# A change to a kernel

A Trainium2 kernel in Tile for eight cores. Each change is traced through the code before it is run; then its result is given, and at the end why.

## The inputs

From the reference program:

~~~python
D_MODEL = 2048
BATCH = 1
SEQ = 256
DEPTH = 1
MIX_WIDTH = D_MODEL
CHUNK = 128
SGU_HEADS = 8
SGU_WIDTH = MIX_WIDTH // 2
SGU_HEAD_DIM = SGU_WIDTH // SGU_HEADS
RET_HEADS = 8
RET_WIDTH = MIX_WIDTH - SGU_WIDTH
RET_HEAD_DIM = RET_WIDTH // RET_HEADS
IN_WIDTH = 2 * SGU_WIDTH + 4 * RET_WIDTH
D_FF = ((8 * D_MODEL // 3 + 255) // 256) * 256
ROPE_BASE = 10000.0
EPS = 1e-6
kernel_name = "hybrid_sgu_retention_block"
_first_inputs = setup_float32
_narrow_inputs = setup_float32
_drawn_inputs = setup_float32
def setup_float32(seed: int = 0) -> dict:
    key = jax.random.key(0)
    ks = jax.random.split(key, 18)
    f = jnp.float32
    n = lambda k, shape, s: jax.random.normal(k, shape, f) * s
    return {
        "x": jax.random.normal(ks[0], (BATCH, SEQ, D_MODEL), f),
        "norm1_g": 1.0 + n(ks[1], (DEPTH, D_MODEL), 0.02),
        "w_in": n(ks[2], (DEPTH, D_MODEL, IN_WIDTH), D_MODEL ** -0.5),
        "sgu_ln_g": 1.0 + n(ks[3], (DEPTH, SGU_HEADS, SGU_HEAD_DIM), 0.02),
        "sgu_ln_b": n(ks[4], (DEPTH, SGU_HEADS, SGU_HEAD_DIM), 0.02),
        "w_spatial": n(ks[5], (DEPTH, SGU_HEADS, CHUNK, CHUNK), CHUNK ** -0.5),
        "b_spatial": 1.0 + n(ks[6], (DEPTH, SGU_HEADS, CHUNK), 0.02),
        "ret_gn_g": 1.0 + n(ks[7], (DEPTH, RET_HEADS, RET_HEAD_DIM), 0.02),
        "ret_gn_b": n(ks[8], (DEPTH, RET_HEADS, RET_HEAD_DIM), 0.02),
        "w_out": n(ks[9], (DEPTH, MIX_WIDTH, D_MODEL), MIX_WIDTH ** -0.5),
        "norm2_g": 1.0 + n(ks[10], (DEPTH, D_MODEL), 0.02),
        "w_gate": n(ks[11], (DEPTH, D_MODEL, D_FF), D_MODEL ** -0.5),
        "w_up": n(ks[12], (DEPTH, D_MODEL, D_FF), D_MODEL ** -0.5),
        "w_down": n(ks[13], (DEPTH, D_FF, D_MODEL), D_FF ** -0.5),
        "final_norm_g": 1.0 + n(ks[14], (D_MODEL,), 0.02),
    }
def setup_float32(seed=0):
    import zlib
    import numpy as np
    out = dict(_first_inputs(seed))
    spreads = {}
    factors = {'sgu_ln_g': 7.903,
     'sgu_ln_b': 7.821,
     'b_spatial': 5.05,
     'ret_gn_g': 8.0,
     'ret_gn_b': 8.0,
     'norm2_g': 5.061,
     'final_norm_g': 2.783}
    for name, (base, spread) in spreads.items():
        noise = np.random.default_rng([zlib.crc32(name.encode()), seed]).standard_normal(out[name].shape)
        drawn = base * np.exp(spread * noise) if base else spread * noise
        out[name] = __import__('jax').numpy.asarray(drawn.astype(out[name].dtype))
    for name, factor in factors.items():
        out[name] = (out[name] * factor).astype(out[name].dtype)
    return out
def setup_float32(seed=0):
    out = dict(_narrow_inputs(seed))
    wider = {'sgu_ln_g': 4.13,
     'sgu_ln_b': 4.11,
     'b_spatial': 3.97,
     'ret_gn_g': 4.27,
     'ret_gn_b': 4.52,
     'final_norm_g': 3.13}
    for name, times in wider.items():
        mean = out[name].mean()
        out[name] = (mean + times * (out[name] - mean)).astype(out[name].dtype)
    return out
def setup_float32(seed=0):
    import zlib
    import numpy as np
    out = dict(_drawn_inputs(seed))
    spreads = {}
    factors = {}
    for name, (base, spread) in spreads.items():
        noise = np.random.default_rng([zlib.crc32(name.encode()), seed]).standard_normal(out[name].shape)
        drawn = base * np.exp(spread * noise) if base else spread * noise
        out[name] = __import__('jax').numpy.asarray(drawn.astype(out[name].dtype))
    for name, factor in factors.items():
        out[name] = (out[name] * factor).astype(out[name].dtype)
    return out
def setup_inputs():
    return {k: jnp.asarray(v).astype(jnp.bfloat16) for k, v in setup_float32(0).items()}
~~~

## The kernel

This version passes the check below.

~~~python
from contextlib import ExitStack
import numpy as np
import ml_dtypes
from concourse import mybir
import concourse.bass as bass
from concourse.replica_groups import get_cc_xor_peer_info
bf = mybir.dt.bfloat16
f32 = mybir.dt.float32
AF = mybir.ActivationFunctionType
OP = mybir.AluOpType
ET = mybir.EngineType
AX = mybir.AxisListType
ALL = ("core_a", "core_b", "hbm")
HEAD = ("core_b", "hbm", "core_a")
P = 128
EPS = 1e-6
D = 2048
FF = 704
def input_shard_spec():
    return {
        "x": (None, None, "core_a"),
        "norm1_g": (None, "core_a"),
        "w_in": (None, "core_a", None),
        "sgu_ln_g": (None, HEAD, None),
        "sgu_ln_b": (None, HEAD, None),
        "w_spatial": (None, HEAD, None, None),
        "b_spatial": (None, HEAD, None),
        "ret_gn_g": (None, HEAD, None),
        "ret_gn_b": (None, HEAD, None),
        "w_out": (None, None, ALL),
        "norm2_g": (None, ALL),
        "w_gate": (None, None, ALL),
        "w_up": (None, None, ALL),
        "w_down": (None, None, ALL),
        "final_norm_g": (ALL,),
    }
def _tables():
    b16 = ml_dtypes.bfloat16
    half = 64
    inv = 1.0 / (10000.0 ** (np.arange(half, dtype=np.float32) / half))
    ang = np.arange(256, dtype=np.float32)[:, None] * inv[None, :]
    cos, sin = np.cos(ang), np.sin(ang)
    rot = np.stack([cos, sin], 0).reshape(2, 2, 128, 64).transpose(2, 0, 1, 3).reshape(128, 256)
    heads = np.array([2 * (r % 4) + r // 4 for r in range(8)], dtype=np.float64)
    lg = np.log(1.0 - np.exp2(-5.0 - heads))
    j = np.arange(128)[:, None]
    i = np.arange(256)[None, :]
    dec = np.where(i >= j, np.exp((i - j)[None] * lg[:, None, None]), 0.0) * 128.0 ** -0.5
    return rot.astype(b16), dec.astype(b16)
def kernel(tc, ins, outs):
    nc = tc.nc
    sy, ac, ve, pe, gp = nc.sync, nc.scalar, nc.vector, nc.tensor, nc.gpsimd
    rot_np, dec_np = _tables()
    rot_d = nc.inline_tensor(rot_np, name="rot_tab")
    dec_d = nc.inline_tensor(dec_np, name="dec_tab")
    with ExitStack() as st:
        sb = st.enter_context(tc.sbuf_pool(name="sb", bufs=1))
        ps = st.enter_context(tc.tile_pool(name="ps", bufs=1, space=bass.MemoryType.PSUM))
        def T(name, shape, dt=bf):
            return sb.tile(shape, dt, name=name)
        def bank(name, b, shape, dt=f32):
            return ps.tile(shape, dt, name=name, tag=f"bank{b}", bufs=1)
        def T2(name, shape, dt=bf):
            return [T(f"{name}{t}", shape, dt) for t in range(2)]
        rec1 = T("rec1", [P, 516])
        rec2 = T2("rec2", [P, 256])
        rec3 = T2("rec3", [P, 256])
        yg = T2("yg", [P, 2, 8, P])
        xg = T2("xg", [P, 2, 8, P])
        xs = T2("xs", [P, 8, 1], f32)
        ag = [[T(f"ag{t}{i}", [P, 8, 256]) for i in range(3)] for t in range(2)]
        fin = [[T("fin00", [P, 8, 256])], [T(f"fin1{h}", [P, 8, P]) for h in range(2)]]
        fs2 = [[T(f"fs2{t}{h}", [P, 8, 1], f32) for h in range(t + 1)] for t in range(2)]
        shared = [rec1, *rec2, *rec3, *yg, *xg, *xs, *ag[0], *ag[1], *fin[0], *fin[1], *fs2[0], *fs2[1]]
        nsem = len(shared) + 4
        xt = T("xt", [P, 2, 1024])
        rows = T("rows", [8, P])
        sy.dma_start(out=xt[:, 0, :], in_=ins["x"][0, 0:P, :])
        ac.dma_start(out=rows[:], in_=ins["norm1_g"].rearrange("o (k p) -> (o k) p", p=P))
        ac.dma_start(out=xt[:, 1, :], in_=ins["x"][0, P:2 * P, :])
        ac.preload_act_table(AF.Silu)
        warm = T("warm", [P, 512])
        ve.memset(warm[:], 0.0)
        nhalf = T("nhalf", [P, 2], f32)
        ve.memset(nhalf[:], -0.5)
        eps = T("eps", [P, 1], f32)
        ve.memset(eps[:], EPS)
        ones = T("ones", [1, P])
        ve.memset(ones[:], 1.0)
        onesf = T("onesf", [P, P], f32)
        ve.memset(onesf[:], 1.0)
        act = [[T(f"act{t}{i}", [P, 256]) for i in range(3)] for t in range(2)]
        for t in range(2):
            ve.memset(act[t][2][64:P, P:256], 0.0)
        eye = T("eye", [P, P])
        tril = T("tril", [P, P])
        ve.memset(eye[:], 0.0)
        ve.memset(tril[:], 1.0)
        gp.affine_select(out=eye[:], in_=eye[:], compare_op=OP.not_equal, fill=1.0, base=0, pattern=[[-1, P]], channel_multiplier=1)
        gp.affine_select(out=tril[:], in_=tril[:], compare_op=OP.is_ge, fill=0.0, base=0, pattern=[[1, P]], channel_multiplier=-1)
        cc = st.enter_context(tc.collective(replica_groups=[list(range(8))], shared_outs=[s[:] for s in shared], sems=nsem))
        sem = iter(list(cc.sems))
        st.enter_context(tc.manual_schedule(engines={ET.PE, ET.Activation, ET.DVE, ET.SP, ET.Pool}))
        pid_v = ve.partition_id()
        aa = ve.snap(pid_v // 4)
        pid = sy.partition_id()
        jj = sy.snap(pid % 4)
        win = sb.tile([P, 6, 8, 256], bf, name="win", tag="win")
        wsrc = ins["w_in"].rearrange("o (k p) (g c) -> (o p) k g c", p=P, g=6)
        Q, K, VR, VS, G, U = 2, 3, 4, 1, 5, 0
        held = {}
        def after(event, dma):
            held.setdefault(event, []).append(dma)
        def happened(event, ins_):
            for d in held.pop(event, ()):
                tc.add_manual_dep(d.ins, ins_.ins.name, mybir.DependencyInfo(
                    mybir.DependencyClass.Sync, mybir.DependencyReason.SCHED_ONLY), reason=event)
        def load(out, in_):
            return sy.dma_start(out=out, in_=in_)
        def load_win(g, k0=0, k1=8):
            return load(win[:, g, k0:k1], wsrc[:, k0:k1, g, bass.ds(jj * 256, 256)])
        rotm = T("rotm", [P, 256])
        rot = rotm[:].rearrange("p (s t d) -> p s t d", s=2, t=2)
        dec = T("dec", [P, 256])
        ws_raw = T("ws_raw", [P, P])
        prm = T("prm", [1, 5, P])
        bcast = T("bcast", [P, 4, P])
        names = ("sgu_ln_g", "sgu_ln_b", "ret_gn_g", "ret_gn_b")
        bc = {n: bcast[:, i] for i, n in enumerate(names)}
        for i, n in enumerate(names + ("b_spatial",)):
            ac.dma_start(out=prm[:, i], in_=ins[n][0, 0:1, :])
        bsp = prm[:, 4]
        n2rows = T("n2rows", [2, P])
        ac.dma_start(out=n2rows[:], in_=ins["norm2_g"].rearrange("o (k p) -> (o k) p", p=P))
        wout = T("wout", [P, 16, 256])
        wo_src = ins["w_out"].rearrange("o (k p) c -> (o p) k c", p=P)
        xres = T("xres", [P, 2, 256])
        wgu = T("wgu", [P, 16, 2 * FF + 64])
        wg_src = ins["w_gate"].rearrange("o (k p) c -> (o p) k c", p=P)
        wu_src = ins["w_up"].rearrange("o (k p) c -> (o p) k c", p=P)
        wd = T("wd", [P, 6, 8, 256])
        gown = T("gown", [P, 256])
        korder = [0, 2, 1, 3] + list(range(4, 16))
        load_win(Q)
        load_win(K)
        load_win(VR)
        load(rotm[:], rot_d[:, :])
        load_win(VS)
        load_win(G, 0, 4)
        load(dec[:], dec_d[bass.ds(pid, 1), :, :].rearrange("o p i -> (o p) i"))
        after("k1", load_win(G, 4, 8))
        load_win(U)
        after("v0", load(ws_raw[:], ins["w_spatial"][0, 0]))
        for q in range(8):
            load(wout[:, 2 * q:2 * q + 2], wo_src[:, 2 * q:2 * q + 2])
        load(xres[:], ins["x"].rearrange("o (t p) c -> (o p) t c", p=P)[:, :, bass.ds(jj * 256, 256)])
        wgu_gate = {2: "u0", 4: "v1", 6: "y0", 12: "x01"}
        for i, k in enumerate(korder):
            for h, src in enumerate((wg_src, wu_src)):
                d = load(wgu[:, k, h * 768:h * 768 + FF], src[:, k, :])
                if 2 * i + h in wgu_gate:
                    after(wgu_gate[2 * i + h], d)
        wd_src = ins["w_down"].rearrange("o (r q) c -> (o q) r c", r=8)
        for f in range(6):
            n = 128 if f < 5 else 64
            d = load(wd[0:n, f], wd_src[f * P:f * P + n])
            if 2 <= f < 5:
                after(f"a0{f - 2}", d)
        load(gown[:], ins["final_norm_g"].rearrange("(o c) -> o c", o=1).to_broadcast([P, 256]))
        def rsqrt(out, in_):
            gp.tensor_tensor(out=out, in0=in_, in1=nhalf[:, 0:out.shape[1]], op=OP.pow)
        nwarm = [0]
        def keep_warm(b, n, w=512):
            nwarm[0] += 1
            a = bank(f"warm{nwarm[0]}", b, [P, 512])
            for _ in range(n):
                pe.matmul(a[:, 0:w], lhsT=warm[:, 0:P], rhs=warm[:, 0:w], start=True, stop=True)
        def swap(dst, pay):
            s = next(sem)
            for arm in tc.SwitchCoreId([ET.Pool], n=128):
                r = arm.logical % 8
                info = get_cc_xor_peer_info(arm.logical, 4, node_id_4=arm.node_id_4)
                cc.remote_dma(dst[:], pay[:, 1 - r // 4], remote_sem=s, pid=info.peer_pid,
                              routing_id=info.peer_routing_id, dma_engine_mask=info.peer_dma_mask)
                cc.wait_inc(s, bin(info.peer_dma_mask).count("1"), acquire=[dst[:]])
        def spread(dst, src, **kw):
            s = next(sem)
            inc = cc.remote_dma_broadcast_einops(dst, src, remote_sem=s, **kw)
            cc.wait_inc(s, inc, acquire=[dst])
        def mine(pay, at=0, n=256):
            return pay[:, bass.ds(aa, 1), at:at + n].rearrange("p o c -> p (o c)")
        keep_warm(7, 5)
        g1 = T("g1", [P, 8])
        prow = bank("prow", 4, [P, 8], bf)
        pe.transpose(out=prow[:], in_=rows[:], identity=eye[0:8, 0:8])
        ve.tensor_copy(out=g1[:], in_=prow[:])
        g2 = T("g2", [P, 2], f32)
        ssq = T("ssq", [P, 2], f32)
        xT = T2("xT", [P, 8, P])
        junk = T("junk", [P, 1024])
        for t in range(2):
            for h in range(2):
                px = bank(f"px{t}{h}", 2 * t + h, [P, 4, P], bf)
                for k in range(4):
                    pe.transpose(out=px[:, k], in_=xt[:, t, (4 * h + k) * P:(4 * h + k + 1) * P], identity=eye[:])
                ve.tensor_tensor(out=xT[t][:, 4 * h:4 * h + 4], in0=px[:],
                                 in1=g1[:, 4 * h:4 * h + 4].unsqueeze(2).to_broadcast([P, 4, P]), op=OP.mult)
            ac.activation(out=junk[:], in_=xt[:, t, :], func=AF.Square, accum_out=ssq[:, t:t + 1])
        pay1 = T("pay1", [P, 2, 516])
        pay2 = T2("pay2", [P, 2, 256])
        pay3 = T2("pay3", [P, 2, 256])
        hl = T("hl", [P, 4])
        ve.tensor_copy(out=hl[:, 0:2], in_=ssq[:])
        ve.tensor_tensor(out=hl[:, 2:4], in0=ssq[:], in1=hl[:, 0:2], op=OP.subtract)
        ve.tensor_copy(out=pay1[:, :, 512:516], in_=hl[:].unsqueeze(1).to_broadcast([P, 2, 4]))
        nproj = [0]
        def proj(g, t, pay, slot, between=None):
            a = bank(f"pj{g}{t}", nproj[0] % 4, [P, 256])
            nproj[0] += 1
            for k in range(8):
                if between is not None and k == 4:
                    between()
                pe.matmul(a[:], lhsT=xT[t][:, k], rhs=win[:, g, k, :], start=(k == 0), stop=(k == 7))
            o = pay[:, :, slot * P:(slot + 1) * P]
            i = a[:].rearrange("p (h c) -> p h c", h=2)
            return ac.copy(out=o, in_=i)
        rrs = T("rrs", [P, 2], f32)
        r2s = T("r2s", [P, 2], f32)
        tot = T("tot", [P, 2], f32)
        et = T("et", [P, 2], f32)
        rr = [rrs[:, t:t + 1] for t in range(2)]
        r2 = [r2s[:, t:t + 1] for t in range(2)]
        sqk = T2("sqk", [P, 2, P])
        t1_ = T2("t1_", [P, 2, P])
        t2_ = T2("t2_", [P, 2, P])
        qk = T2("qk", [P, 2, P])
        qkT = T2("qkT", [P, 2, P])
        sc = T2("sc", [P, 256])
        svv = T2("svv", [P, 2, P])
        on = T2("on", [P, P])
        sgu = T2("sgu", [P, 2, P])
        sl = T2("sl", [P, P])
        y = T2("y", [P, 2, P])
        yT = T2("yT", [P, 256])
        def rms_scale():
            ve.tensor_tensor(out=tot[:], in0=rec1[:, 512:514], in1=rec1[:, 514:516], op=OP.add)
            ve.tensor_tensor(out=tot[:], in0=tot[:], in1=ssq[:], op=OP.add)
            ve.tensor_scalar(out=tot[:], in0=tot[:], scalar1=1.0 / D, scalar2=EPS, op0=OP.mult, op1=OP.add)
            rsqrt(rrs[:], tot[:])
        def rms_more():
            ve.tensor_scalar(out=et[:], in0=tot[:], scalar1=EPS, scalar2=None, op0=OP.mult)
            ve.reciprocal(out=r2s[:], in_=tot[:])
        def rotary(t):
            ve.tensor_tensor(out=sqk[t][:].rearrange("p a c -> p (a c)"), in0=mine(pay1, t * 256, 256),
                             in1=rec1[:, t * 256:t * 256 + 256], op=OP.add)
            v = sqk[t][:].rearrange("p a (h d) -> p a h d", h=2)
            a, b, o = [z[:].rearrange("p a (h d) -> p a h d", h=2) for z in (t1_[t], t2_[t], qk[t])]
            ve.tensor_tensor(out=a, in0=v, in1=rot[:, 0, t].unsqueeze(1).unsqueeze(1).to_broadcast([P, 2, 2, 64]), op=OP.mult)
            ve.tensor_tensor(out=b, in0=v, in1=rot[:, 1, t].unsqueeze(1).unsqueeze(1).to_broadcast([P, 2, 2, 64]), op=OP.mult)
            ve.tensor_tensor(out=o[:, :, 0], in0=a[:, :, 0], in1=b[:, :, 1], op=OP.subtract)
            ve.tensor_tensor(out=o[:, :, 1], in0=a[:, :, 1], in1=b[:, :, 0], op=OP.add)
        def qk_transpose(t):
            pq = bank(f"pq{t}", 6, [P, 2, P], bf)
            for a in range(2):
                pe.transpose(out=pq[:, a], in_=qk[t][:, a], identity=eye[:])
            ac.copy(out=qkT[t][:], in_=pq[:])
        psc = {}
        def scores(t):
            p = bank(f"psc{t}", 7, [P, 256])
            for u in range(t + 1):
                pe.matmul(p[:, u * P:(u + 1) * P], lhsT=qkT[u][:, 1], rhs=qkT[t][:, 0], start=True, stop=True)
            for u in range(t + 1):
                i = ve.scalar_tensor_tensor(out=sc[t][:, u * P:(u + 1) * P], in0=p[:, u * P:(u + 1) * P], scalar=r2[u],
                                        in1=dec[:, (t - u) * P:(t - u + 1) * P], op0=OP.mult, op1=OP.mult)
            happened(f"sc{t}", i)
        po = {}
        def retain(t):
            po[t] = bank(f"po{t}", 4, [P, P])
            for u in range(t + 1):
                pe.matmul(po[t][:], lhsT=sc[t][:, u * P:(u + 1) * P], rhs=svv[u][:, 0], start=(u == 0), stop=(u == t))
        def values(t):
            ve.tensor_tensor(out=svv[t][:].rearrange("p a c -> p (a c)"), in0=mine(pay2[t]), in1=rec2[t][:], op=OP.add)
        mvs, kns = {}, {}
        def norm_stats(name, t, src):
            stt = T(f"{name}_st{t}", [P, 6], f32)
            mv = mvs[name, t] = T(f"{name}_mv{t}", [P, 2], f32)
            k = kns[name, t] = T(f"{name}_k{t}", [P, 1], f32)
            ve.bn_stats(out=stt[:], in_=src)
            ve.bn_aggr(out=mv[:], in_=stt[:])
            ve.tensor_tensor(out=mv[:, 1:2], in0=mv[:, 1:2], in1=et[:, t:t + 1], op=OP.add)
            rsqrt(k[:], mv[:, 1:2])
        vg = T2("vg", [P, P])
        mg = T2("mg", [P, P])
        wk = T2("wk", [P, P])
        og = T2("og", [P, P])
        def spatial_gain(t):
            ve.tensor_tensor(out=vg[t][:], in0=svv[t][:, 1], in1=bc["sgu_ln_g"], op=OP.mult)
            ve.tensor_scalar(out=mg[t][:], in0=bc["sgu_ln_g"], scalar1=mvs["ln", t][:, 0:1], scalar2=-1.0, op0=OP.mult, op1=OP.mult)
        def spatial_scale(t):
            ve.tensor_scalar(out=wk[t][:], in0=wsT[:], scalar1=kns["ln", t][:], scalar2=None, op0=OP.mult)
        pmx = {}
        def mix(t):
            pmx[t] = bank(f"pmx{t}", 5, [P, P])
            pe.matmul(pmx[t][:], lhsT=bsp, rhs=ones[:], start=True, stop=False)
            pe.matmul(pmx[t][:], lhsT=wsT[:], rhs=bc["sgu_ln_b"], start=False, stop=False)
            pe.matmul(pmx[t][:], lhsT=wk[t][:], rhs=mg[t][:], start=False, stop=False)
            pe.matmul(pmx[t][:], lhsT=wk[t][:], rhs=vg[t][:], start=False, stop=True)
        def group_gain(t):
            ve.scalar_tensor_tensor(out=og[t][:], in0=po[t][:], scalar=mvs["gn", t][:, 0:1], in1=bc["ret_gn_g"],
                                    op0=OP.subtract, op1=OP.mult)
        def group_scale(t):
            ve.scalar_tensor_tensor(out=on[t][:], in0=og[t][:], scalar=kns["gn", t][:], in1=bc["ret_gn_b"],
                                    op0=OP.mult, op1=OP.add)
        def gates(t):
            ve.tensor_tensor(out=sgu[t][:].rearrange("p a c -> p (a c)"), in0=mine(pay3[t]), in1=rec3[t][:], op=OP.add)
            ac.activation(out=sl[t][:], in_=sgu[t][:, 0], func=AF.Silu, scale=rr[t])
            ve.scalar_tensor_tensor(out=y[t][:, 0], in0=sgu[t][:, 1], scalar=rr[t], in1=pmx[t][:], op0=OP.mult, op1=OP.mult)
            ve.tensor_tensor(out=y[t][:, 1], in0=on[t][:], in1=sl[t][:], op=OP.mult)
        def gather_y(t):
            py = [bank(f"py{t}{a}", 6 + a, [P, P], bf) for a in range(2)]
            for a in range(2):
                pe.transpose(out=py[a][:], in_=y[t][:, a], identity=eye[:])
            ac.copy(out=yT[t][:, 0:P], in_=py[0][:])
            happened(f"y{t}", ve.tensor_copy(out=yT[t][:, P:256], in_=py[1][:]))
            for a in range(2):
                spread(yg[t][:, a], yT[t][:, a * P:(a + 1) * P], repeat="R p f -> S p R f")
        proj(Q, 0, pay1, 0)
        proj(Q, 1, pay1, 2)
        proj(K, 0, pay1, 1)
        happened("k1", proj(K, 1, pay1, 3))
        pn2 = bank("pn2", 5, [P, 2], bf)
        pe.transpose(out=pn2[:], in_=n2rows[:], identity=eye[0:2, 0:2])
        ve.tensor_copy(out=g2[:], in_=pn2[:])
        pbc = bank("pbc", 6, [P, 4, P])
        pe.matmul(pbc[:], lhsT=ones[:], rhs=prm[:, 0:4], start=True, stop=True)
        ac.copy(out=bcast[:], in_=pbc[:])
        swap(rec1, pay1)
        proj(VR, 0, pay2[0], 0)
        rms_scale()
        rotary(0)
        rms_more()
        rotary(1)
        happened("v0", proj(VS, 0, pay2[0], 1))
        swap(rec2[0], pay2[0])
        proj(VR, 1, pay2[1], 0)
        proj(G, 0, pay3[0], 0)
        qk_transpose(0)
        qk_transpose(1)
        happened("u0", proj(U, 0, pay3[0], 1, between=lambda: scores(0)))
        swap(rec3[0], pay3[0])
        values(0)
        norm_stats("ln", 0, svv[0][:, 1])
        retain(0)
        norm_stats("gn", 0, po[0][:])
        pws = bank("pws", 6, [P, P], bf)
        pe.transpose(out=pws[:], in_=ws_raw[:], identity=eye[:])
        wsT = T("wsT", [P, P])
        ve.tensor_tensor(out=wsT[:], in0=pws[:], in1=tril[:], op=OP.mult)
        spatial_gain(0)
        spatial_scale(0)
        group_gain(0)
        group_scale(0)
        happened("v1", proj(VS, 1, pay2[1], 1))
        swap(rec2[1], pay2[1])
        mix(0)
        gates(0)
        proj(G, 1, pay3[1], 0)
        gather_y(0)
        proj(U, 1, pay3[1], 1)
        swap(rec3[1], pay3[1])
        scores(1)
        values(1)
        norm_stats("ln", 1, svv[1][:, 1])
        spatial_gain(1)
        pxr = bank("pxr", 2, [P, 2, 2, P], bf)
        for t in range(2):
            for m in range(2):
                pe.transpose(out=pxr[:, t, m], in_=xres[:, t, m * P:(m + 1) * P], identity=eye[:])
        xresT = T("xresT", [P, 2, 2, P])
        xresG = T("xresG", [P, 2, 2, P], f32)
        ac.copy(out=xresT[:], in_=pxr[:])
        for m in range(2):
            ve.tensor_scalar(out=xresG[:, :, m], in0=xresT[:, :, m], scalar1=g2[:, m:m + 1], scalar2=None, op0=OP.mult)
        retain(1)
        norm_stats("gn", 1, po[1][:])
        group_gain(1)
        spatial_scale(1)
        x1T = T2("x1T", [P, 2, P])
        x1b = T2("x1b", [P, 256])
        payx = T2("payx", [P, 2, P])
        sx = T2("sx", [P, 1], f32)
        hr = [(h % 2) * 4 + h // 2 for h in range(8)]
        pout = {}
        def out_proj(t):
            pout[t] = [bank(f"pout{t}{m}", 1 + 2 * m, [P, P]) for m in range(2)]
            for a in range(2):
                for m in range(2):
                    for k in range(8):
                        pe.matmul(pout[t][m][:], lhsT=wout[:, 8 * a + k, m * P:(m + 1) * P], rhs=yg[t][:, a, hr[k]],
                                  start=(a == 0 and k == 0), stop=(a == 1 and k == 7))
                    if a == 1:
                        i = ve.scalar_tensor_tensor(out=payx[t][:, m], in0=pout[t][m][:], scalar=g2[:, m:m + 1],
                                                    in1=xresG[:, t, m], op0=OP.mult, op1=OP.add)
                        happened(f"x{t}{m}", i)
                        spread(xg[t][:, m], payx[t][:, m], repeat="R p f -> S p R f")
        def residual(t):
            for m in range(2):
                ve.tensor_tensor(out=x1T[t][:, m], in0=pout[t][m][:], in1=xresT[:, t, m], op=OP.add)
            pxx = bank(f"pxx{t}", 1, [P, 256], bf)
            for m in range(2):
                pe.transpose(out=pxx[:, m * P:(m + 1) * P], in_=x1T[t][:, m], identity=eye[:])
            ac.copy(out=x1b[t][:], in_=pxx[:])
            ac.activation(out=junk[:, 0:256], in_=x1b[t][:], func=AF.Square, accum_out=sx[t][:])
            spread(xs[t][:], sx[t][:], repeat="R p f -> S p R f")
        keep_warm(3, 3)
        out_proj(0)
        mix(1)
        group_scale(1)
        gates(1)
        gather_y(1)
        residual(0)
        gu = [[bank(f"gu{t}{i}", (4, 5, 6, 7, 0, 2)[3 * t + i], [P, 4, P]) for i in range(3)] for t in range(2)]
        rf = T2("rf", [P, 1], f32)
        fs = T2("fs", [P, 1], f32)
        diag = T2("diag", [P, P], f32)
        rfb = T2("rfb", [P, P], f32)
        def unit(t, i, j, k):
            if i < 2:
                o = j // 2 * 768 + (2 * i + j % 2) * P
            else:
                o = (512, 640, 1280)[j]
            pe.matmul(gu[t][i][:, j], lhsT=wgu[:, k, o:o + P], rhs=xg[t][:, k % 2, k // 2],
                      start=False, stop=(k == 15 and j == (3 if i < 2 else 2)))
        def ready(t, i):
            pe.matmul(gu[t][i][:].rearrange("p j c -> p (j c)"), lhsT=warm[:, 0:P], rhs=warm[:], start=True, stop=False)
        def join_tail(k):
            ac.copy(out=wgu[:, k, FF:768], in_=wgu[:, k, 1408:1472])
        def gate_up(t, k):
            if t == 0:
                join_tail(k)
            for i in range(3):
                for j in range(4 if i < 2 else 3):
                    unit(t, i, j, k)
        def ffn_scale(t, b):
            ve.tensor_reduce(out=fs[t][:], in_=xs[t][:], axis=AX.XY, op=OP.add)
            ve.tensor_scalar(out=fs[t][:], in0=fs[t][:], scalar1=1.0 / D, scalar2=EPS, op0=OP.mult, op1=OP.add)
            rsqrt(rf[t][:], fs[t][:])
            ve.tensor_scalar(out=diag[t][:], in0=eye[:], scalar1=rf[t][:], scalar2=None, op0=OP.mult)
            p = bank(f"prf{t}", b, [P, P])
            pe.matmul(p[:], lhsT=onesf[:], rhs=diag[t][:], start=True, stop=True)
            ve.tensor_copy(out=rfb[t][:], in_=p[:])
        gs = [[T(f"gs{t}{i}", [P, 2, P]) for i in range(3)] for t in range(2)]
        uh = [T("uh", [64, P])] * 2
        def activate(t, i):
            p, s = gu[t][i], gs[t][i]
            ve.tensor_tensor(out=s[:], in0=p[:, 0:2], in1=rfb[t][:].unsqueeze(1).to_broadcast([P, 2, P]), op=OP.mult)
            if i == 2:
                ac.copy(out=uh[t][:], in_=p[64:P, 1])
            ac.activation(out=s[:], in_=s[:], func=AF.Silu)
            a = act[t][i][:].rearrange("p (j c) -> p j c", j=2)
            if i < 2:
                d = ve.tensor_tensor(out=a, in0=s[:], in1=p[:, 2:4], op=OP.mult)
            else:
                ve.tensor_tensor(out=a[:, 0], in0=s[:, 0], in1=p[:, 2], op=OP.mult)
                d = ve.tensor_tensor(out=a[0:64, 1], in0=s[0:64, 1], in1=uh[t][:], op=OP.mult)
            happened(f"a{t}{i}", d)
            spread(ag[t][i][:], act[t][i][:], repeat="R p f -> S p R f")
        x2 = T2("x2", [P, 256])
        x2g = T2("x2g", [P, 256])
        s2 = [[T(f"s2{t}{h}", [P, 1], f32) for h in range(2)] for t in range(2)]
        obs = sb.tile([P, 2, 8, 2, P], bf, name="obs", tag="win")
        ob = [obs[:, t] for t in range(2)]
        ss = T2("ss", [P, 2], f32)
        sv = T2("sv", [P, 1], f32)
        kf = T2("kf", [P, 1], f32)
        pd = {}
        def down(t, h, b, fs_):
            w = 256 if t == 0 else 128
            if fs_[0] == 0:
                pd[t, h] = bank(f"dp{t}{h}", b, [P, w])
            for f in fs_:
                n = 128 if f < 5 else 64
                for r in range(8):
                    pe.matmul(pd[t, h][:], lhsT=ag[t][f // 2][0:n, r, (f % 2) * P:(f % 2 + 1) * P], rhs=wd[0:n, f, r, h * w:h * w + w],
                              start=(f == 0 and r == 0), stop=(f == 5 and r == 7))
        def send(t, h):
            w = 256 if t == 0 else 128
            c = slice(h * w, h * w + w)
            i = ve.scalar_tensor_tensor(out=x2[t][:, c], in0=pd[t, h][:], scalar=rf[t][:], in1=x1b[t][:, c], op0=OP.mult, op1=OP.add)
            if t == 1 and h == 1:
                happened("o0", i)
            ac.activation(out=junk[:, 0:w], in_=x2[t][:, c], func=AF.Square, accum_out=s2[t][h][:])
            ve.tensor_tensor(out=x2g[t][:, c], in0=x2[t][:, c], in1=gown[:, c], op=OP.mult)
            spread(fs2[t][h][:], s2[t][h][:], repeat="R p f -> S p R f")
            spread(fin[t][h][:], x2g[t][:, c], repeat="R p f -> S p R f")
        def total(t, h):
            ve.tensor_reduce(out=ss[t][:, h:h + 1], in_=fs2[t][h][:], axis=AX.XY, op=OP.add)
        def finish(t):
            if t:
                ve.tensor_tensor(out=ss[t][:, 0:1], in0=ss[t][:, 0:1], in1=ss[t][:, 1:2], op=OP.add)
            ac.activation(out=sv[t][:], in_=ss[t][:, 0:1], func=AF.Sqrt, scale=1.0 / D, bias=eps[:])
            ve.reciprocal(out=kf[t][:], in_=sv[t][:])
            def part(eng, r0, r1):
                for h in range(2):
                    src = fin[1][h][:, r0:r1] if t else fin[0][0][:, r0:r1, h * P:(h + 1) * P]
                    if eng is ve:
                        ve.tensor_scalar(out=ob[t][:, r0:r1, h], in0=src, scalar1=kf[t][:], scalar2=None, op0=OP.mult)
                    else:
                        ac.activation(out=ob[t][:, r0:r1, h], in_=src, func=AF.Copy, scale=kf[t][:])
            part(ve, 0, 4)
            part(ac, 6, 8)
            part(ve, 4, 6)
            if t:
                for e, (r0, r1) in ((sy, (0, 4)), (ac, (4, 8))):
                    e.dma_start(out=outs[0][0, P:2 * P, r0 * 256:r1 * 256], in_=ob[t][:, r0:r1].rearrange("p r h c -> p (r h c)"))
            else:
                after("o0", sy.dma_start(out=outs[0][0, 0:P, :], in_=ob[t].rearrange("p r h c -> p (r h c)")))
        for t in range(2):
            for i in range(3):
                ready(t, i)
        early = 3
        for k in korder[:3]:
            gate_up(0, k)
        out_proj(1)
        residual(1)
        n1 = 0
        for m, k in enumerate(korder):
            if m < 3:
                continue
            gate_up(0, k)
            if m == 5:
                ffn_scale(0, 1)
            if m == 9:
                ffn_scale(1, 3)
            if m in (8, 11, 14):
                gate_up(1, korder[n1])
                n1 += 1
        for i in range(3):
            activate(0, i)
        for i in range(3):
            for j in range(4 if i < 2 else 3):
                for k in korder[early:]:
                    unit(1, i, j, k)
            activate(1, i)
        ac.preload_act_table(AF.Sqrt)
        down(0, 0, 4, range(6))
        send(0, 0)
        down(1, 0, 5, range(4))
        down(1, 1, 6, range(4))
        down(1, 0, 5, range(4, 6))
        total(0, 0)
        finish(0)
        send(1, 0)
        down(1, 1, 6, range(4, 6))
        send(1, 1)
        total(1, 0)
        total(1, 1)
        finish(1)
~~~

## The check

Each version is built for the chip and then run in the instruction-level simulator with its race detector on. The run must end, and the outputs must be finite and agree with the reference within bounds. A version can fail by a data race, a semaphore race, a deadlock, NaN or inf, wrong values, a read of memory that it has not written, or a refusal by the build. The simulator fills memory that was never written with NaN and refuses most reads of bytes that still belong to an earlier tile. Tile gives a tile its slot at its first write; tiles of one tag take their slots in the order in which the code first writes them, while other ready work may be reordered; a deadlock over slots is found when the kernel is built.

## Change 1, to the kernel above

~~~diff
--- before.py
+++ after.py
@@ -63,15 +63,16 @@
         def T2(name, shape, dt=bf):
             return [T(f"{name}{t}", shape, dt) for t in range(2)]
         rec1 = T("rec1", [P, 516])
-        rec2 = T2("rec2", [P, 256])
-        rec3 = T2("rec3", [P, 256])
+        rec2 = T("rec2", [P, 256])
+        rec3 = T("rec3", [P, 512])
+        rec4 = T("rec4", [P, 256])
         yg = T2("yg", [P, 2, 8, P])
         xg = T2("xg", [P, 2, 8, P])
         xs = T2("xs", [P, 8, 1], f32)
         ag = [[T(f"ag{t}{i}", [P, 8, 256]) for i in range(3)] for t in range(2)]
         fin = [[T("fin00", [P, 8, 256])], [T(f"fin1{h}", [P, 8, P]) for h in range(2)]]
         fs2 = [[T(f"fs2{t}{h}", [P, 8, 1], f32) for h in range(t + 1)] for t in range(2)]
-        shared = [rec1, *rec2, *rec3, *yg, *xg, *xs, *ag[0], *ag[1], *fin[0], *fin[1], *fs2[0], *fs2[1]]
+        shared = [rec1, rec2, rec3, rec4, *yg, *xg, *xs, *ag[0], *ag[1], *fin[0], *fin[1], *fs2[0], *fs2[1]]
         nsem = len(shared) + 4
         xt = T("xt", [P, 2, 1024])
         rows = T("rows", [8, P])
@@ -128,10 +129,10 @@
         names = ("sgu_ln_g", "sgu_ln_b", "ret_gn_g", "ret_gn_b")
         bc = {n: bcast[:, i] for i, n in enumerate(names)}
         for i, n in enumerate(names + ("b_spatial",)):
-            ac.dma_start(out=prm[:, i], in_=ins[n][0, 0:1, :])
+            gp.dma_start(out=prm[:, i], in_=ins[n][0, 0:1, :])
         bsp = prm[:, 4]
         n2rows = T("n2rows", [2, P])
-        ac.dma_start(out=n2rows[:], in_=ins["norm2_g"].rearrange("o (k p) -> (o k) p", p=P))
+        gp.dma_start(out=n2rows[:], in_=ins["norm2_g"].rearrange("o (k p) -> (o k) p", p=P))
         wout = T("wout", [P, 16, 256])
         wo_src = ins["w_out"].rearrange("o (k p) c -> (o p) k c", p=P)
         xres = T("xres", [P, 2, 256])
@@ -154,7 +155,7 @@
         for q in range(8):
             load(wout[:, 2 * q:2 * q + 2], wo_src[:, 2 * q:2 * q + 2])
         load(xres[:], ins["x"].rearrange("o (t p) c -> (o p) t c", p=P)[:, :, bass.ds(jj * 256, 256)])
-        wgu_gate = {2: "u0", 4: "v1", 6: "y0", 12: "x01"}
+        wgu_gate = {0: "u0", 2: "g1", 4: "y0", 7: "x01"}
         for i, k in enumerate(korder):
             for h, src in enumerate((wg_src, wu_src)):
                 d = load(wgu[:, k, h * 768:h * 768 + FF], src[:, k, :])
@@ -207,8 +208,9 @@
                                  in1=g1[:, 4 * h:4 * h + 4].unsqueeze(2).to_broadcast([P, 4, P]), op=OP.mult)
             ac.activation(out=junk[:], in_=xt[:, t, :], func=AF.Square, accum_out=ssq[:, t:t + 1])
         pay1 = T("pay1", [P, 2, 516])
-        pay2 = T2("pay2", [P, 2, 256])
-        pay3 = T2("pay3", [P, 2, 256])
+        pay2 = T("pay2", [P, 2, 256])
+        pay3 = T("pay3", [P, 2, 512])
+        pay4 = T("pay4", [P, 2, 256])
         hl = T("hl", [P, 4])
         ve.tensor_copy(out=hl[:, 0:2], in_=ssq[:])
         ve.tensor_tensor(out=hl[:, 2:4], in0=ssq[:], in1=hl[:, 0:2], op=OP.subtract)
@@ -260,7 +262,7 @@
             ve.tensor_tensor(out=o[:, :, 0], in0=a[:, :, 0], in1=b[:, :, 1], op=OP.subtract)
             ve.tensor_tensor(out=o[:, :, 1], in0=a[:, :, 1], in1=b[:, :, 0], op=OP.add)
         def qk_transpose(t):
-            pq = bank(f"pq{t}", 6, [P, 2, P], bf)
+            pq = bank(f"pq{t}", (6, 4)[t], [P, 2, P], bf)
             for a in range(2):
                 pe.transpose(out=pq[:, a], in_=qk[t][:, a], identity=eye[:])
             ac.copy(out=qkT[t][:], in_=pq[:])
@@ -279,7 +281,7 @@
             for u in range(t + 1):
                 pe.matmul(po[t][:], lhsT=sc[t][:, u * P:(u + 1) * P], rhs=svv[u][:, 0], start=(u == 0), stop=(u == t))
         def values(t):
-            ve.tensor_tensor(out=svv[t][:].rearrange("p a c -> p (a c)"), in0=mine(pay2[t]), in1=rec2[t][:], op=OP.add)
+            ve.tensor_tensor(out=svv[t][:].rearrange("p a c -> p (a c)"), in0=mine((pay2, pay3)[t], 0), in1=(rec2, rec3)[t][:, 0:256], op=OP.add)
         mvs, kns = {}, {}
         def norm_stats(name, t, src):
             stt = T(f"{name}_st{t}", [P, 6], f32)
@@ -312,7 +314,7 @@
             ve.scalar_tensor_tensor(out=on[t][:], in0=og[t][:], scalar=kns["gn", t][:], in1=bc["ret_gn_b"],
                                     op0=OP.mult, op1=OP.add)
         def gates(t):
-            ve.tensor_tensor(out=sgu[t][:].rearrange("p a c -> p (a c)"), in0=mine(pay3[t]), in1=rec3[t][:], op=OP.add)
+            ve.tensor_tensor(out=sgu[t][:].rearrange("p a c -> p (a c)"), in0=mine((pay3, pay4)[t], (256, 0)[t]), in1=(rec3[:, 256:512], rec4[:])[t], op=OP.add)
             ac.activation(out=sl[t][:], in_=sgu[t][:, 0], func=AF.Silu, scale=rr[t])
             ve.scalar_tensor_tensor(out=y[t][:, 0], in0=sgu[t][:, 1], scalar=rr[t], in1=pmx[t][:], op0=OP.mult, op1=OP.mult)
             ve.tensor_tensor(out=y[t][:, 1], in0=on[t][:], in1=sl[t][:], op=OP.mult)
@@ -328,50 +330,53 @@
         proj(Q, 1, pay1, 2)
         proj(K, 0, pay1, 1)
         happened("k1", proj(K, 1, pay1, 3))
+        swap(rec1, pay1)
+        proj(VR, 0, pay2, 0)
+        rms_scale()
+        rotary(0)
+        rms_more()
+        rotary(1)
+        proj(VR, 1, pay3, 0)
         pn2 = bank("pn2", 5, [P, 2], bf)
         pe.transpose(out=pn2[:], in_=n2rows[:], identity=eye[0:2, 0:2])
         ve.tensor_copy(out=g2[:], in_=pn2[:])
         pbc = bank("pbc", 6, [P, 4, P])
         pe.matmul(pbc[:], lhsT=ones[:], rhs=prm[:, 0:4], start=True, stop=True)
         ac.copy(out=bcast[:], in_=pbc[:])
-        swap(rec1, pay1)
-        proj(VR, 0, pay2[0], 0)
-        rms_scale()
-        rotary(0)
-        rms_more()
-        rotary(1)
-        happened("v0", proj(VS, 0, pay2[0], 1))
-        swap(rec2[0], pay2[0])
-        proj(VR, 1, pay2[1], 0)
-        proj(G, 0, pay3[0], 0)
+        happened("v0", proj(VS, 0, pay2, 1))
+        swap(rec2, pay2)
+        proj(VS, 1, pay3, 1)
         qk_transpose(0)
+        proj(G, 0, pay3, 2)
         qk_transpose(1)
-        happened("u0", proj(U, 0, pay3[0], 1, between=lambda: scores(0)))
-        swap(rec3[0], pay3[0])
+        pws = bank("pws", 5, [P, P], bf)
+        pe.transpose(out=pws[:], in_=ws_raw[:], identity=eye[:])
+        wsT = T("wsT", [P, P])
         values(0)
         norm_stats("ln", 0, svv[0][:, 1])
+        happened("u0", proj(U, 0, pay3, 3, between=lambda: scores(0)))
+        ve.tensor_tensor(out=wsT[:], in0=pws[:], in1=tril[:], op=OP.mult)
+        swap(rec3, pay3)
         retain(0)
         norm_stats("gn", 0, po[0][:])
-        pws = bank("pws", 6, [P, P], bf)
-        pe.transpose(out=pws[:], in_=ws_raw[:], identity=eye[:])
-        wsT = T("wsT", [P, P])
-        ve.tensor_tensor(out=wsT[:], in0=pws[:], in1=tril[:], op=OP.mult)
         spatial_gain(0)
         spatial_scale(0)
         group_gain(0)
+        happened("g1", proj(G, 1, pay4, 0))
         group_scale(0)
-        happened("v1", proj(VS, 1, pay2[1], 1))
-        swap(rec2[1], pay2[1])
         mix(0)
         gates(0)
-        proj(G, 1, pay3[1], 0)
+        proj(U, 1, pay4, 1)
+        swap(rec4, pay4)
         gather_y(0)
-        proj(U, 1, pay3[1], 1)
-        swap(rec3[1], pay3[1])
         scores(1)
         values(1)
         norm_stats("ln", 1, svv[1][:, 1])
+        retain(1)
+        norm_stats("gn", 1, po[1][:])
         spatial_gain(1)
+        spatial_scale(1)
+        group_gain(1)
         pxr = bank("pxr", 2, [P, 2, 2, P], bf)
         for t in range(2):
             for m in range(2):
@@ -380,11 +385,7 @@
         xresG = T("xresG", [P, 2, 2, P], f32)
         ac.copy(out=xresT[:], in_=pxr[:])
         for m in range(2):
-            ve.tensor_scalar(out=xresG[:, :, m], in0=xresT[:, :, m], scalar1=g2[:, m:m + 1], scalar2=None, op0=OP.mult)
-        retain(1)
-        norm_stats("gn", 1, po[1][:])
-        group_gain(1)
-        spatial_scale(1)
+            ac.activation(out=xresG[:, :, m], in_=xresT[:, :, m], func=AF.Copy, scale=g2[:, m:m + 1])
         x1T = T2("x1T", [P, 2, P])
         x1b = T2("x1b", [P, 256])
         payx = T2("payx", [P, 2, P])
@@ -403,23 +404,21 @@
                                                     in1=xresG[:, t, m], op0=OP.mult, op1=OP.add)
                         happened(f"x{t}{m}", i)
                         spread(xg[t][:, m], payx[t][:, m], repeat="R p f -> S p R f")
-        def residual(t):
             for m in range(2):
                 ve.tensor_tensor(out=x1T[t][:, m], in0=pout[t][m][:], in1=xresT[:, t, m], op=OP.add)
+        def residual(t):
             pxx = bank(f"pxx{t}", 1, [P, 256], bf)
             for m in range(2):
                 pe.transpose(out=pxx[:, m * P:(m + 1) * P], in_=x1T[t][:, m], identity=eye[:])
             ac.copy(out=x1b[t][:], in_=pxx[:])
             ac.activation(out=junk[:, 0:256], in_=x1b[t][:], func=AF.Square, accum_out=sx[t][:])
             spread(xs[t][:], sx[t][:], repeat="R p f -> S p R f")
-        keep_warm(3, 3)
-        out_proj(0)
         mix(1)
         group_scale(1)
         gates(1)
+        out_proj(0)
         gather_y(1)
-        residual(0)
-        gu = [[bank(f"gu{t}{i}", (4, 5, 6, 7, 0, 2)[3 * t + i], [P, 4, P]) for i in range(3)] for t in range(2)]
+        gu = [[bank(f"gu{t}{i}", (0, 2, 4, 5, 6, 7)[3 * t + i], [P, 4, P]) for i in range(3)] for t in range(2)]
         rf = T2("rf", [P, 1], f32)
         fs = T2("fs", [P, 1], f32)
         diag = T2("diag", [P, P], f32)
@@ -436,8 +435,9 @@
         def join_tail(k):
             ac.copy(out=wgu[:, k, FF:768], in_=wgu[:, k, 1408:1472])
         def gate_up(t, k):
-            if t == 0:
-                join_tail(k)
+            at = korder.index(k)
+            if t == 0 and at + 1 < 16:
+                join_tail(korder[at + 1])
             for i in range(3):
                 for j in range(4 if i < 2 else 3):
                     unit(t, i, j, k)
@@ -515,24 +515,23 @@
                     e.dma_start(out=outs[0][0, P:2 * P, r0 * 256:r1 * 256], in_=ob[t][:, r0:r1].rearrange("p r h c -> p (r h c)"))
             else:
                 after("o0", sy.dma_start(out=outs[0][0, 0:P, :], in_=ob[t].rearrange("p r h c -> p (r h c)")))
-        for t in range(2):
-            for i in range(3):
-                ready(t, i)
-        early = 3
-        for k in korder[:3]:
-            gate_up(0, k)
+        for i in range(3):
+            ready(0, i)
+        early = 4
+        join_tail(korder[0])
         out_proj(1)
-        residual(1)
+        for i in range(3):
+            ready(1, i)
         n1 = 0
         for m, k in enumerate(korder):
-            if m < 3:
-                continue
             gate_up(0, k)
-            if m == 5:
+            if m < 2:
+                residual(m)
+            if m == 4:
                 ffn_scale(0, 1)
-            if m == 9:
+            if m == 6:
                 ffn_scale(1, 3)
-            if m in (8, 11, 14):
+            if m in (5, 8, 11, 14):
                 gate_up(1, korder[n1])
                 n1 += 1
         for i in range(3):
@@ -543,15 +542,15 @@
                     unit(1, i, j, k)
             activate(1, i)
         ac.preload_act_table(AF.Sqrt)
-        down(0, 0, 4, range(6))
+        down(0, 0, 0, range(6))
         send(0, 0)
-        down(1, 0, 5, range(4))
-        down(1, 1, 6, range(4))
-        down(1, 0, 5, range(4, 6))
+        down(1, 0, 2, range(4))
+        down(1, 1, 4, range(4))
+        down(1, 0, 2, range(4, 6))
         total(0, 0)
         finish(0)
         send(1, 0)
-        down(1, 1, 6, range(4, 6))
+        down(1, 1, 4, range(4, 6))
         send(1, 1)
         total(1, 0)
         total(1, 1)
~~~

### Trace

**Step 1. The hunks in order.**
- Receive tiles: `rec2` [P,256], `rec3` [P,512], `rec4` [P,256] replace two pairs. `shared` shrinks, and `nsem` with it.
- `prm` and `n2rows` loads move from `ac` to `gp`.
- `wgu_gate` becomes `{0: "u0", 2: "g1", 4: "y0", 7: "x01"}`.
- `pay2` [P,2,256], `pay3` [P,2,512], `pay4` [P,2,256].
- `pq1` moves from bank 6 to bank 4.
- `values` and `gates` take new slices of `pay*` and `rec*`.
- The middle is reordered: swap 1 comes before `pn2`/`pbc`, `pws` moves to bank 5, four swaps replace five, `retain(1)` comes earlier.
- `xresG` moves from DVE to ACT.
- `x1T` adds move into `out_proj`. `out_proj(0)` follows `gates(1)`. `keep_warm(3, 3)` goes.
- `gu` banks become (0,2,4,5,6,7). `join_tail` runs one k ahead.
- Tail loop: `early = 4`, residuals inside the loop, `ready(1)` after `out_proj(1)`. `down` uses banks 0, 2, 4.

**Step 2. Semaphore count.**
`shared` holds 4 rec + 2 yg + 2 xg + 2 xs + 6 ag + 3 fin + 3 fs2 = 22, so `nsem` = 26. Takers of `next(sem)`: 4 swaps, 4 in `gather_y`, 4 in `out_proj`, 2 xs, 6 ag, 3 fs2, 3 fin = 26. The iterator is used exactly to its end. Each semaphore has one transfer and one `wait_inc`, so no foreign increment can satisfy a wait.

**Step 3. Payload layout.**
`proj` writes `pay[:, :, slot * P:(slot + 1) * P]`. `pay3` gets VR1 in 0:128, VS1 in 128:256, G0 in 256:384, U0 in 384:512. All four copies precede `swap(rec3, pay3)` in the code, and the swap sends `pay[:, 1 - r // 4]`, a [P,512] view into [P,512]. `values(1)` reads 0:256 on both sides and gives svv = [VR, VS]. `gates(0)` reads 256:512 on both sides and gives sgu = [G, U]. `gates(1)` reads `pay4` 0:256 and `rec4`: G1, U1. `rec2` is exactly 256 wide, so `[:, 0:256]` is in bounds. Both reads of `rec3` follow the acquire of the whole tile.

**Step 4. Small loads on Pool.**
Could the Pool DMAs be refused, or sit behind a wait? They are plain bf16 copies without cast or transpose, DRAM to SBUF; the Trainium skill's DMA page allows plain DMAs from GpSimd. They are traced before the first Pool wait, in `swap(rec1, pay1)`, so `pbc` and `pn2` get their operands without any swap finishing. The page warns that descriptor generation can be delayed by VectorE's port lock; that costs time only.

**Step 5. PSUM banks, in first-write order.**
- 0: px00, Q0, VR0, G0, gu00, dp00.
- 1: px01, Q1, VR1, U0, pout00, pout10, pxx0, pxx1, prf0.
- 2: px10, K0, VS0, G1, pxr, gu01, dp10.
- 3: px11, K1, VS1, U1, pout01, pout11, prf1.
- 4: prow, pq1, po0, po1, gu02, dp11.
- 5: pn2, pws, pmx0, pmx1, gu10.
- 6: pbc, pq0, py00, py10, gu11.
- 7: warm1, psc0, py01, psc1, py11, gu12.

The tightest is bank 1. Does pout10 need a slot that pout00 still holds? Formerly `residual(0)` read pout00; now the `x1T` adds sit at the end of `out_proj(0)` on DVE, before `out_proj(1)` on PE. pxx0 then follows the adds of `out_proj(1)`. Closed by the moved `ve.tensor_tensor(out=x1T[t][:, m], ...)`.

Bank 7: py01's reader is the yT copy, which DVE runs before the psc1 multiply. Bank 4: pq1 is copied by ACT before po0's first matmul needs the slot; po0 is last read in `group_gain(0)`, ahead of `retain(1)`; po1 in `group_gain(1)`, ahead of `ready(0, 2)`. Bank 5: pws is read by the wsT multiply, before `mix(0)`. Bank 2: pxr is read by the ACT copy, before `ready(0, 1)`. The `dp` tiles follow `activate(0, i)` on gu00, gu01 and gu02.

**Step 6. Pool order against ACT, DVE and PE.**
From swap1 on, Pool runs swap1, rsqrt rrs, swap2, rsqrt ln0, swap3, rsqrt gn0, swap4, yg0 twice, rsqrt ln1, rsqrt gn1, xg0 twice, yg1 twice, xg1 twice, xs0, xs1, rsqrt of ffn 0, of ffn 1, then the ag, fs2 and fin broadcasts.

Swap2 needs VS0, which follows `pn2` and `pbc` on PE; both need only loads, the early `eye` and `ones`, and free banks. The rsqrt of ln0 needs `values(0)`, fed by swap2. Swap3 needs U0, and PE reaches it past `pws`. `pws` needs `ws_raw`, released by event "v0" (VS0's copy, already past), and bank 5 from the `g2` copy, which follows `rotary(1)` and needs swap1 only.

Does swap4 close a cycle? It needs U1's ACT copy, behind the Silu of `gates(0)` on ACT. That Silu needs `sgu` from rec3, delivered by swap3, which is earlier on Pool. The DVE instructions ahead of that sgu add include `group_scale(0)`, needing the gn0 rsqrt, also before swap4. No cycle.

`gates(1)` needs rec4 and the gn1 rsqrt, both ahead of the xg0 broadcasts. `out_proj(0)` on PE needs yg0 and, for DVE, `xresG` from ACT. All cores run the same order.

**Step 7. Gated loads on SP.**
SP order: win parts, `ws_raw` (v0), eight wout, xres, then wgu index 0 (u0), 2 (g1), 4 (y0), 7 (x01). Every key has its `happened`: u0 on U0, g1 on G1, y0 in `gather_y(0)`, x01 in `out_proj(0)`. The dropped "v1" has no holder left. Does any event need a later load? U0 needs win U, dec and `ws_raw`, all earlier on SP. x01 needs wout and xres, also earlier. The first `join_tail`, on ACT, comes after `out_proj(0)` in the code. No cycle.

**Step 8. join_tail one ahead.**
`join_tail(korder[0])` runs first; at position 0 `gate_up(0, 0)` joins k=2, at 7 it joins position 8, at 14 it joins 15, at 15 none. All 16 tails are written before their units. For t=1 the first trip is at m=5 with k=0, long joined. The column copy writes 704:768 only, disjoint from both loads.

**Step 9. Accumulation counts.**
t=0 covers m = 0..15, once each. t=1 takes positions 0..3 at m = 5, 8, 11, 14, then `korder[4:]`: 16 in all. `ready(1, i)` precedes m=5 and starts each bank with zeros; the stop falls on k=15, last in both orders. The skill's PSUM page says a second `first_mm` in a bank would clear bits; no other group shares a gu bank.

**Step 10. Tail order and new operands.**
`residual(0)` runs at m=0 and `residual(1)` at m=1, before `ffn_scale` at 4 and 6, so xs and both broadcasts precede the rsqrt. `x1b` is written before `send`. The ACT `xresG` copy takes a [P,1] f32 scale and writes f32 SBUF, a legal form on the ScalarE page; `g2` is written long before. `retain(1)` follows `values(1)` and `scores(1)`. SBUF bytes of rec and pay are unchanged: 2048 for rec2 to rec4, twice that for pay2 to pay4.

**Step 11. Weighing.**
No fault was found. The riskiest new access is the reuse of bank 1 by pout10 before `residual(0)`, closed by the `x1T` adds inside `out_proj`. Second is `rec3` split between `values(1)` and `gates(0)`, closed by the matching slices. What remains is builder behaviour around Pool DMAs inside the collective scope, for which the printed lines show no obstacle. The forecast is a pass.

Verdict before the run: it passes the check (chance of passing: 86 in 100).

### Result

The version passed the check.

## Why change 1 passed

A near version deadlocked:

~~~text
concourse.bass_interp.DeadlockException: Deadlock detected!
Tile pout10_1695 (needed by I-1697, InstMatmult from kernel.py::400) is waiting for a slot of tag 'bank1' of pool 'ps' (bufs=1); all of that tag's slots are held by pout00_1605.
If the tiles on a line above must be live at the same time, raise bufs= for their tag or give some of them another tag.
Core 0, ins I-234, InstDMACopy from kernel.py::120 deadlocked waiting for instruction I-2007, InstTensorTensor from kernel.py::462 to complete in instruction I-234
Core 0, ins I-235, InstDMACopy from kernel.py::120 deadlocked waiting for instruction I-2012, InstTensorTensor from kernel.py::462 to complete in instruction I-235
[cut]
~~~

From that version to this one:

~~~diff
--- before.py
+++ after.py
@@ -405,7 +405,7 @@
                         happened(f"x{t}{m}", i)
                         spread(xg[t][:, m], payx[t][:, m], repeat="R p f -> S p R f")
-        def residual(t):
             for m in range(2):
                 ve.tensor_tensor(out=x1T[t][:, m], in0=pout[t][m][:], in1=xresT[:, t, m], op=OP.add)
+        def residual(t):
             pxx = bank(f"pxx{t}", 1, [P, 256], bf)
             for m in range(2):
~~~

The tightest point is `bank1`: with `bufs=1`, `pout00` must lose its last reader before `pout10` is first written. `out_proj(1)` is now traced before `residual(0)`, which runs at `m == 0` of the tail loop. The lines that keep this right are the `x1T` adds, moved above `def residual(t):` into `out_proj`. All reads of `pout00` and `pout01` are then on DVE before `out_proj(1)` begins.

The near version differs only in leaving those adds inside `residual`. There the adds on `pout00` follow, on DVE, the `payx` step that reads `pout10`; that step needs PE's matmuls into `pout10`; those need the slot that the adds would free. `manual_schedule` covers PE and DVE, so the order in the code stands. The message says it directly: `pout10_1695` waits for a slot of `bank1`, "held by pout00_1605". The stuck `InstDMACopy` I-234 and I-235 are likely `wd` loads gated on `activate`, downstream of the cycle.

In the earlier passing kernel the call `residual(0)` stood before `out_proj(1)`, which protected the same adds. The deciding rule, one live tile per single-slot tag, comes from the code and the message.

On a chip. No chip run of this version is shown, and a pass in the simulator leaves that open.

The trace in hindsight. The forecast was right. Step 5 decided it: it asked whether `pout10` needs a slot that `pout00` still holds and closed it with the moved adds.

Step 2, "Each semaphore has one transfer", is false for 22 of the 26 slots: a broadcast slot collects pushes from all eight cores. On each core's path each slot is announced once; the arms of a swap may announce different totals.

Step 4, "the first Pool wait, in `swap(rec1, pay1)`", is false: `cc.wait_inc` there executes nothing and holds no engine, and the earlier `gp.affine_select` calls already depend on `ve.memset`. The small loads still precede the first send.

Step 7, "U0 needs win U, dec and `ws_raw`", is false for `dec`: the event `u0` is U0's copy on ACT, and before it only the DVE multiply of `scores(0)` reads `dec`, which that copy does not wait for. The conclusion stands, since `dec` is loaded earlier on SP in any case.

The pass settles for the simulator the doubt about Pool DMAs inside the collective scope.

To carry over. When a change moves a producer of a single-slot PSUM tag ahead of a function that reads the previous tile, check that every read of the old tile precedes, in each in-order engine stream, the first instruction that needs the new one.
